# A change to a kernel

A Trainium2 kernel in Tile for eight cores. Each change is traced through the code before it is run; then its result is given, and at the end why.

## The inputs

From the reference program:

~~~python
D_MODEL = 1024
BATCH = 1
SEQ = 1024
DEPTH = 1
MIX_WIDTH = D_MODEL
RET_HEADS = 4
RET_DK = MIX_WIDTH // (2 * RET_HEADS)
RET_DV = MIX_WIDTH // (2 * RET_HEADS)
RET_WIDTH = RET_HEADS * RET_DV
RET_CHUNK = 128
DIFF_HEADS = 4
DIFF_DQK = MIX_WIDTH // (4 * DIFF_HEADS)
DIFF_DV = 2 * DIFF_DQK
DIFF_WIDTH = DIFF_HEADS * DIFF_DV
Q_BLOCK = 128
IN_SPLITS = [RET_HEADS * RET_DK, RET_HEADS * RET_DK, RET_WIDTH, RET_WIDTH,
             DIFF_HEADS * 2 * DIFF_DQK, DIFF_HEADS * 2 * DIFF_DQK, DIFF_WIDTH]
IN_COLS = sum(IN_SPLITS)
IN_OFFSETS = [int(o) for o in np.cumsum(IN_SPLITS)[:-1]]
PEER_HEADS = 8
PEER_TOPK = 16
N_KEYS = 128
N_EXPERTS = N_KEYS * N_KEYS
PEER_DQ = 256
PEER_TOKEN_BLOCK = 128
RMS_EPS = 1e-6
NEG_INF = -1e30
kernel_name = "hybrid_retnet_diffattn_peer"
_drawn_inputs = setup_float32
def setup_float32(seed: int = 0) -> dict:
    key = jax.random.key(0)
    ks = jax.random.split(key, 13)
    f = jnp.float32
    x = jax.random.normal(ks[0], (BATCH, SEQ, D_MODEL), f)
    norm_mix_g = 1.0 + 0.02 * jax.random.normal(ks[1], (DEPTH, D_MODEL), f)
    w_in = jax.random.normal(ks[2], (DEPTH, D_MODEL, IN_COLS), f) * D_MODEL ** -0.5
    diff_lambda = 0.1 * jax.random.normal(ks[3], (DEPTH, 4, DIFF_DQK), f)
    diff_subln_g = 1.0 + 0.02 * jax.random.normal(ks[4], (DEPTH, DIFF_DV), f)
    w_out = jax.random.normal(ks[5], (DEPTH, MIX_WIDTH, D_MODEL), f) * MIX_WIDTH ** -0.5
    norm_ffn_g = 1.0 + 0.02 * jax.random.normal(ks[6], (DEPTH, D_MODEL), f)
    peer_wq = jax.random.normal(ks[7], (DEPTH, D_MODEL, PEER_HEADS * PEER_DQ), f) * D_MODEL ** -0.5
    peer_subkeys = jax.random.normal(ks[8], (DEPTH, PEER_HEADS, 2, N_KEYS, PEER_DQ // 2), f) * (PEER_DQ // 2) ** -0.5
    peer_u = jax.random.normal(ks[9], (DEPTH, N_EXPERTS, D_MODEL), f) * D_MODEL ** -0.5
    peer_v = jax.random.normal(ks[10], (DEPTH, N_EXPERTS, D_MODEL), f) * PEER_TOPK ** -0.5
    final_norm_g = 1.0 + 0.02 * jax.random.normal(ks[11], (D_MODEL,), f)
    return {"x": x, "norm_mix_g": norm_mix_g, "w_in": w_in, "diff_lambda": diff_lambda,
            "diff_subln_g": diff_subln_g, "w_out": w_out, "norm_ffn_g": norm_ffn_g,
            "peer_wq": peer_wq, "peer_subkeys": peer_subkeys, "peer_u": peer_u,
            "peer_v": peer_v, "final_norm_g": final_norm_g}
def setup_float32(seed=0):
    import zlib
    import numpy as np
    out = dict(_drawn_inputs(seed))
    spreads = {}
    factors = {'diff_lambda': 7.069, 'diff_subln_g': 4.006, 'norm_ffn_g': 9.808, 'final_norm_g': 8.041}
    for name, (base, spread) in spreads.items():
        noise = np.random.default_rng([zlib.crc32(name.encode()), seed]).standard_normal(out[name].shape)
        drawn = base * np.exp(spread * noise) if base else spread * noise
        out[name] = __import__('jax').numpy.asarray(drawn.astype(out[name].dtype))
    for name, factor in factors.items():
        out[name] = (out[name] * factor).astype(out[name].dtype)
    return out
def setup_inputs():
    return {k: jnp.asarray(v).astype(jnp.bfloat16) for k, v in setup_float32(0).items()}
~~~

## The kernel

This version passes the check below. Parts that the changes do not touch are left out, as marked.

~~~python
from contextlib import ExitStack
import numpy as np
import ml_dtypes
import concourse.bass as bass
import concourse.tile as tile
from concourse import mybir
from concourse.replica_groups import get_hbm_peer
F32 = mybir.dt.float32
F16 = mybir.dt.float16
BF = mybir.dt.bfloat16
U16 = mybir.dt.uint16
OP = mybir.AluOpType
AF = mybir.ActivationFunctionType
AX = mybir.AxisListType
GROUPS = [list(range(8))]
SEG = [16 // (a + 1) for a in range(16)]
START = np.cumsum([0] + SEG)[:16]
NCAND = sum(SEG)
BIGNEG = -3.0e38
def input_shard_spec():
    return {}
def _tables():
    r = np.arange(128)
    m = np.arange(128)
    dmask = np.zeros((8, 128, 2, 4, 128), np.float64)
# ... lines 26 to 45 left out
    return dict(
        dmask=dmask.astype(np.float16),
# ... lines 48 to 53 left out
        ones=np.ones((128, 128), np.float16),
        idf=np.eye(128).astype(np.float16),
        idb=np.eye(128).astype(ml_dtypes.bfloat16),
        iotax=np.broadcast_to(np.arange(128)[None, :, None], (128, 128, 16)).astype(np.float16),
        dec=np.broadcast_to(dec[None], (128, dec.size)).astype(np.float16),
    )
def kernel(tc, ins, outs):
# ... lines 61 to 64 left out
    ET = mybir.EngineType
# ... lines 66 to 68 left out
    V, S, G, T = nc.vector, nc.scalar, nc.gpsimd, nc.tensor
    K = 1024
    def xchg(dst, src, stream, rearrange=None, repeat=None):
        with tc.collective(replica_groups=GROUPS, shared_outs=[dst], sems=1, stream=stream) as cc:
            (recv,) = cc.sems
            inc = cc.remote_dma_broadcast_einops(dst, src, remote_sem=recv, rearrange=rearrange, repeat=repeat)
            cc.wait_inc(recv, inc, acquire=[dst])
    with ExitStack() as es:
        cst = es.enter_context(tc.sbuf_pool(name="cst", bufs=1))
        big = es.enter_context(tc.sbuf_pool(name="big", bufs=1))
        sm = es.enter_context(tc.sbuf_pool(name="sm", bufs=3))
        ph = ExitStack()
        pools = [ph.enter_context(tc.psum_pool(name="psA1", bufs=3)), ph.enter_context(tc.psum_pool(name="psB1", bufs=2))]
        def bt(shape, dt, off, name):
            return big.tile(shape, dt, offset=int(off), name=name)
        def pa(shape, dt, name):
            return pools[0].tile(shape, dt, name=name, tag="a")
        def pb(shape, dt, name):
            return pools[1].tile(shape, dt, name=name, tag="b")
        idf = cst.tile([128, 128], F16, name="idf")
        idb = cst.tile([128, 128], BF, name="idb")
        gmix = cst.tile([128, 8], BF, name="gmix")
        gffn = cst.tile([128, 8], BF, name="gffn")
        xt = [bt([128, 2, 1024], BF, (96 + 4 * q) * K, f"x{q}") for q in range(2)]
        xv = x[0].rearrange("(i e two r) d -> e two r i d", e=2, two=2, r=64)
        def load_x(hf):
            for e in range(2):
                nc.sync.dma_start(
                    out=xt[hf][64 * e:64 * e + 64, :, :],
                    in_=xv[e, bass.ds(spar, 1), :, 2 * hf:2 * hf + 2, :].rearrange("o r i d -> (o r) i d"))
# ... lines 99 to 104 left out
        def load_w(s):
            nc.sync.dma_start(out=wdst[s], in_=wv[s, :, :, bass.ds(shead, 1), :].rearrange("p k o c -> p k (o c)"))
        nc.scalar.dma_start(out=idb[:], in_=tab["idb"][:, :])
        nc.scalar.dma_start(out=gmix[:], in_=ins["norm_mix_g"][0].rearrange("(k p) -> p k", p=128), allow_slow_non_contiguous=True)
        wrm = cst.tile([128, 1], F32, name="wrm")
        G.memset(wrm[:], 0.0)
        S.activation(out=wrm[:], in_=wrm[:], func=AF.Exp)
        ones = cst.tile([128, 128], F16, name="ones")
        load_x(0)
# ... lines 114 to 116 left out
        load_w(1)
        nc.sync.dma_start(out=ones[:], in_=tab["ones"][:, :])
        load_w(4)
        load_w(0)
# ... lines 121 to 133 left out
        negh = cst.tile([128, 16], F32, name="negh")
# ... lines 135 to 147 left out
        for z in (2, 6, 3):
            load_w(z)
        dmask = bt([128, 2, 4, 128], F16, 126 * K, "dmask")
        dl = cst.tile([128, 4, 64], BF, name="dl")
        gsub = cst.tile([128, 128], BF, name="gsub")
        def load_misc():
            first = nc.sync.dma_start(out=dl[:], in_=ins["diff_lambda"][0:1, :, :].to_broadcast([128, 4, 64]))
            nc.sync.dma_start(out=gsub[:], in_=ins["diff_subln_g"][0:1, :].to_broadcast([128, 128]))
            nc.sync.dma_start(out=gffn[:], in_=ins["norm_ffn_g"][0].rearrange("(k p) -> p k", p=128), allow_slow_non_contiguous=True)
            nc.sync.dma_start(out=dmask[:], in_=tab["dmask"][bass.ds(spid, 1), :, :, :, :].rearrange("o p u d m -> (o p) u d m"))
            return first
        gmf = cst.tile([128, 8], F32, name="gmf")
        V.tensor_copy(out=gmf[:], in_=gmix[:])
        def pow_rstd(dst, n):
            G.tensor_tensor(out=dst, in0=dst, in1=negh[0:n, 0:dst.shape[1]], op=OP.pow)
        ss4 = cst.tile([128, 4], F32, name="ss4")
        rs4 = cst.tile([128, 4], F32, name="rs4")
        rs4h = cst.tile([128, 4], F32, name="rs4h")
        xT = bt([128, 8, 512], F16, 145 * K, "xT")
        rB = bt([128, 512], F32, 165 * K, "rB")
        wz = bt([128, 512], BF, 155 * K, "wz")
        V.memset(wz[:], 0.0)
        def warm(n):
            ps = pa([128, 512], F32, "warm")
            for _ in range(n):
                T.matmul(ps[:], wz[:, 0:128], wz[:], start=True, stop=True)
        def xpose(hf):
            for z in range(2):
                ps = (pb if hf == 0 else pa)([128, 4, 2, 128], BF, f"pt{hf}{z}")
                for k in range(4):
                    for j in range(2):
                        kt = 4 * z + k
                        T.transpose(ps[:, k, j, :], xt[hf][:, j, kt * 128:(kt + 1) * 128], idb[:])
                cols = slice(hf * 256, (hf + 1) * 256)
                if z == 0 or hf == 0:
                    V.tensor_tensor(out=xT[:, 4 * z:4 * z + 4, cols], in0=ps[:].rearrange("p k j m -> p k (j m)"), in1=gmf[:, 4 * z:4 * z + 4].unsqueeze(2).to_broadcast([128, 4, 256]), op=OP.mult)
                else:
                    for k in range(4):
                        S.activation(out=xT[:, 4 + k, cols], in_=ps[:, k, :, :].rearrange("p j m -> p (j m)"), func=AF.Copy, scale=gmf[:, 4 + k:5 + k])
        def norm_sq(js):
            for j in js:
                src = xt[j // 2][:, j % 2, :]
                junk = bt([128, 1024], BF, (167 + 2 * (j % 2)) * K, f"junk{j}")
                if j != 2:
                    S.activation(out=junk[:], in_=src, func=AF.Square, accum_out=ss4[:, j:j + 1])
                else:
                    V.scalar_tensor_tensor(out=junk[:], in0=src, scalar=1.0, in1=src, op0=OP.mult, op1=OP.mult, accum_out=ss4[:, j:j + 1])
        def norms():
            V.tensor_scalar(out=rs4[:], in0=ss4[:], scalar1=1.0 / 1024, scalar2=1e-6, op0=OP.mult, op1=OP.add)
            pow_rstd(rs4[:], 128)
            V.tensor_scalar(out=rs4h[:], in0=rs4[:], scalar1=0.5, scalar2=None, op0=OP.mult)
        def norm_rows():
            pr = pa([128, 4, 128], F32, "prB")
            for j in range(4):
                dg = sm.tile([128, 128], F16, name="dg", bufs=4)
                V.tensor_scalar(out=dg[:], in0=idf[:], scalar1=rs4[:, j:j + 1], scalar2=None, op0=OP.mult)
                T.matmul(pr[:, j, :], ones[:], dg[:], start=True, stop=True)
            S.activation(out=rB[:], in_=pr[:].rearrange("p j m -> p (j m)"), func=AF.Copy)
        kr = [bt([128, 512], F16, (135 + u) * K, f"kr{u}") for u in range(2)]
        qr = bt([128, 512], F16, 137 * K, "qr")
        sil = bt([128, 4, 128], F32, 143 * K, "sil")
        def proj_mm(s, kts, ps=None):
            if ps is None:
                ps = pa([128, 512], F32, "pp")
            for kt in kts:
                T.matmul(ps[:], win[s][:, kt, :], xT[:, kt, :], start=kt == 0, stop=kt == 7)
            return ps
        def proj_ev(s, ps):
            if s == 1:
                return V.tensor_tensor(out=kr[0][:], in0=ps[:], in1=rB[:], op=OP.mult)
            elif s == 0:
                V.tensor_tensor(out=qr[:], in0=ps[:], in1=rB[:], op=OP.mult)
            elif s == 5:
                V.tensor_tensor(out=kA[0][0:64, :], in0=ps[0:64, :], in1=rB[0:64, :], op=OP.mult)
                V.tensor_tensor(out=kB[0][64:128, :], in0=ps[64:128, :], in1=rB[64:128, :], op=OP.mult)
            else:
                V.scalar_tensor_tensor(out=qA[0:64, :], in0=ps[0:64, :], scalar=0.125, in1=rB[0:64, :], op0=OP.mult, op1=OP.mult)
                V.scalar_tensor_tensor(out=qB[64:128, :], in0=ps[64:128, :], scalar=0.125, in1=rB[64:128, :], op0=OP.mult, op1=OP.mult)
        def proj_vg(b):
            ps = pb([128, 384], F32, "pp")
            for kt in range(8):
                T.matmul(ps[:], xT[:, kt, b * 128:(b + 1) * 128], wvg[:, kt, :, :].rearrange("p s c -> p (s c)"), start=kt == 0, stop=kt == 7)
            vlast = S.activation(out=vv[0][:, b, :, 0:128], in_=ps[:, 0:256].rearrange("p (s c) -> p s c", s=2), func=AF.Copy, scale=rs4[:, b:b + 1])
            th = sm.tile([128, 128], F32, name="th", bufs=2)
            rg = sm.tile([128, 128], F32, name="rg", bufs=2)
            S.activation(out=th[:], in_=ps[:, 256:384], func=AF.Tanh, scale=rs4h[:, b:b + 1])
            V.tensor_scalar(out=rg[:], in0=ps[:, 256:384], scalar1=rs4[:, b:b + 1], scalar2=None, op0=OP.mult)
            V.scalar_tensor_tensor(out=sil[:, b, :], in0=th[:], scalar=1.0, in1=rg[:], op0=OP.add, op1=OP.mult)
            return vlast
        ysend = bt([128, 8, 2, 64], F16, 161 * K, "ysend")
        yrecv = bt([128, 2, 8, 64], F16, 163 * K, "yrecv")
        nlam = cst.tile([128, 1], F32, name="nlam")
        gsf = cst.tile([128, 128], F32, name="gsf")
        PT, smk = {}, {}
        halves = ((qA, kA, 96), (qB, kB, 32))
        def blk(i):
            return slice(i * 128, (i + 1) * 128)
        psS = {}
        def att_s(i, z):
            n = i + 1
            q_, k_, row = halves[z]
            ps = psS[i, z] = pa([128, 2, 512], F32, "psS")
            for u in range(2):
                if i:
                    T.matmul(ps[:, u, 0:i * 128], q_[:, blk(i)], k_[u][:, 0:i * 128], start=True, stop=True)
                T.matmul(ps[:, u, blk(i)], q_[:, blk(i)], k_[u][:, blk(i)], start=True, stop=False)
                T.matmul(ps[:, u, blk(i)], idb[:], causal[:, 0, u, :], start=False, stop=True)
            with nc.allow_low_precision("row max rounded to fp16"):
                V.tensor_reduce(out=nmw[z][i][:, row:row + 1], in_=ps[:, :, 0:n * 128], axis=AX.XY, op=OP.max, negate=True)
        def att_p(i, z):
            q_, k_, row = halves[z]
            pn = psS[i, z][:, 0, 0:128]
            T.matmul(pn, nmw[z][i][:], idf[:], start=True, stop=True)
            S.activation(out=q_[row:row + 1, blk(i)], in_=psS[i, z][row:row + 1, 0, 0:128], func=AF.Copy)
        def att_t(i, z):
            n = i + 1
            q_, k_, row = halves[z]
            ps = pa([128, 2, 4, 128], F32, "psT")
            for u in range(2):
                for kb in range(n):
                    T.matmul(ps[:, u, kb, :], k_[u][:, blk(kb)], q_[:, blk(i)], start=True, stop=kb != i)
                    if kb == i:
                        T.matmul(ps[:, u, kb, :], idb[:], causal[:, 1, u, :], start=False, stop=True)
            PT[i, z] = bt([128, 2, 4, 128], F16, (96 + 4 * i + 2 * z) * K, f"PT{i}{z}")
            S.activation(out=PT[i, z][:, :, 0:n, :], in_=ps[:, :, 0:n, :], func=AF.Exp)
        def att_r(i):
            n = i + 1
            smk[i] = bt([128, 2, 4, 128], F16, (145, 147, 167, 169)[i] * K, f"smk{i}")
            for u in range(2):
                ps = pb([128, 4, 128], F32, "pr")
                for kb in range(n):
                    T.matmul(ps[:, kb, :], kr[u][:, blk(kb)], qr[:, blk(i)], start=True, stop=True)
                V.tensor_tensor(out=smk[i][:, u, 0:n, :], in0=ps[:, 0:n, :], in1=dmask[:, u, 3 - i:4, :], op=OP.mult)
        po = {}
        pos = {}
        def att_av(i):
            late = i < 2
            po = (pa if late else pb)([128, 3, 130], F32, "po")
            kbs = [(u, kb) for u in range(2) for kb in range(i + 1)]
            for z in range(3):
                w = 129
                for t, (u, kb) in enumerate(kbs):
                    lhs = smk[i] if z == 0 else PT[i, z - 1]
                    T.matmul(po[:, z, 0:w], lhs[:, u, kb, :], vv[u][:, kb, min(z, 1), 0:w], start=t == 0, stop=t == len(kbs) - 1)
            if late:
                pos[i] = po
                return
            pos[i] = bt([128, 3, 130], F32, (112 + 2 * i) * K, f"pos{i}")
            if i % 2:
                S.activation(out=pos[i][:, :, 0:129], in_=po[:, :, 0:129], func=AF.Copy)
            else:
                V.tensor_copy(out=pos[i][:, :, 0:129], in_=po[:, :, 0:129])
        def att_norm(g):
            ssr = sm.tile([128, 2], F32, name="ssr", bufs=2)
            ssd = sm.tile([128, 2], F32, name="ssd", bufs=2)
            for j in (1, 0):
                jk = sm.tile([128, 128], F16, name="jk", bufs=2)
                S.activation(out=jk[:], in_=pos[2 * g + j][:, 0, 0:128], func=AF.Square, accum_out=ssr[:, j:j + 1])
            V.tensor_scalar(out=ssr[:], in0=ssr[:], scalar1=4.0 / 128, scalar2=4e-6, op0=OP.mult, op1=OP.add)
            pow_rstd(ssr[:], 128)
            dyl = {}
            for j in (1, 0):
                p_ = pos[2 * g + j]
                rz = sm.tile([128, 2], F32, name="rz", bufs=4)
                V.reciprocal(out=rz[:].unsqueeze(2), in_=p_[:, 1:3, 128:129])
                V.tensor_tensor(out=rz[:, 1:2], in0=rz[:, 1:2], in1=nlam[:], op=OP.mult)
                dy = dyl[j] = bt([128, 128], F32, (112 + 2 * j) * K, f"dy{j}")[:] if g == 0 else p_[:, 1, 0:128]
                V.tensor_scalar(out=dy, in0=p_[:, 1, 0:128], scalar1=rz[:, 0:1], scalar2=None, op0=OP.mult)
                V.scalar_tensor_tensor(out=dy, in0=p_[:, 2, 0:128], scalar=rz[:, 1:2], in1=dy, op0=OP.mult, op1=OP.add)
                jk2 = sm.tile([128, 128], F16, name="jk", bufs=2)
                V.scalar_tensor_tensor(out=jk2[:], in0=dy, scalar=1.0, in1=dy, op0=OP.mult, op1=OP.mult, accum_out=ssd[:, j:j + 1])
            V.tensor_scalar(out=ssd[:], in0=ssd[:], scalar1=1.0 / 128, scalar2=1e-6, op0=OP.mult, op1=OP.add)
            pow_rstd(ssd[:], 128)
            yy = sm.tile([128, 2, 2, 128], F16, name="yy", bufs=2)
            for j in range(2):
                i = 2 * g + j
                V.scalar_tensor_tensor(out=yy[:, 0, j, :], in0=pos[i][:, 0, 0:128], scalar=ssr[:, j:j + 1], in1=sil[:, i, :], op0=OP.mult, op1=OP.mult)
            for j in range(2):
                V.scalar_tensor_tensor(out=yy[:, 1, j, :], in0=dyl[j], scalar=ssd[:, j:j + 1], in1=gsf[:], op0=OP.mult, op1=OP.mult)
            return yy
        def att_yT(g, yy):
            pty = pb([128, 2, 2, 128], F16, "pty")
            for k in range(2):
                for j in range(2):
                    T.transpose(pty[:, k, j, :], yy[:, k, j, :], idf[:])
            return V.tensor_copy(out=ysend[:, 4 * g:4 * g + 4, :, :].rearrange("p (j s) k m -> p k j s m", j=2), in_=pty[:].rearrange("p k j (s m) -> p k j s m", s=2))
        uT = [bt([128, 8, 128], BF, 2 * K * (e + 4), f"uT{e}") for e in range(16)]
        uview = ins["peer_u"][0]
        un = {}
        def load_u(e1):
            un[e1] = bt([128, 1024], BF, (155, 157, 159, 171, 173, 175, 177, 179, 181, 155, 157, 165, 167, 169, 171, 173)[e1] * K, f"un{e1}")
            return nc.sync.dma_start(out=un[e1][:], in_=uview[bass.ds(spid * 2048 + e1 * 128, 128), :])
        def upose(e1, eng=None):
            pt = pb([128, 8, 128], BF, "pu")
            for kt in range(8):
                T.transpose(pt[:, kt, :], un[e1][:, kt * 128:(kt + 1) * 128], idb[:])
            eng = eng or ("a" if e1 % 2 else "v")
            if eng == "a":
                S.activation(out=uT[e1][:], in_=pt[:], func=AF.Copy)
            else:
                V.tensor_copy(out=uT[e1][:], in_=pt[:])
        with tc.manual_schedule(engines={ET.PE}):
            warm(9)
            norm_sq((0, 1))
            xpose(0)
            xpose(1)
            norm_sq((2, 3))
            norms()
            warm(12)
        gfp = cst.tile([128, 128], BF, name="gfp")
        g8 = cst.tile([8, 128], BF, name="g8")
        rep8 = cst.tile([8, 128], BF, name="rep8")
        blk8 = cst.tile([128, 128], F32, name="blk8")
        blk4 = cst.tile([64, 64], F32, name="blk4")
        rep4 = cst.tile([4, 64], BF, name="rep4")
        g4 = cst.tile([4, 256], BF, name="g4")
        gfp4 = cst.tile([64, 256], BF, name="gfp4")
        gff = cst.tile([128, 8], F32, name="gff")
        ups = iter(range(16))
        def up(k=1, eng=None):
            for _ in range(k):
                upose(next(ups), eng)
        def after(inst, dep):
            tc.add_manual_dep(inst.ins, dep.ins.name, mybir.DependencyInfo(mybir.DependencyClass.Sync, mybir.DependencyReason.DATA), reason="bulk loads follow the key/value exchange")
        remote = [(kA[1][0:64, :], kA[0][0:64, :]), (kB[1][64:128, :], kB[0][64:128, :]), (kr[1][:], kr[0][:]), (vv[1][:], vv[0][:])]
        with tc.manual_schedule(engines={ET.PE, ET.SP}):
# ... lines 374 to 378 left out
            def load_q(kt):
                return nc.sync.dma_start(out=wqs[:, kt, :], in_=wq[0, kt * 128:(kt + 1) * 128, :])
            def load_wo(q):
                return nc.sync.dma_start(out=wo[:, 2 * q:2 * q + 2, :], in_=wov[:, 2 * q:2 * q + 2, :])
            xown = bt([128, 1024], BF, 153 * K, "xown")
# ... lines 384 to 389 left out
            U = [(3, 0), (3, 1), (2, 0), (2, 1), (1, 0), (1, 1), (0, 0), (0, 1)]
            with tc.collective(replica_groups=GROUPS, shared_outs=[d for d, _ in remote], sems=4, stream="kv") as cc:
                for arm in tc.SwitchCoreId([ET.Pool], n=128):
                    peer = get_hbm_peer(arm.pa)
                    for (d, s_), sem in zip(remote[:3], cc.sems):
                        cc.remote_dma(d, s_, remote_sem=sem, pid=peer.peer_pid, routing_id=peer.peer_routing_id, dma_engine_mask=peer.peer_dma_mask)
                for (d, s_), sem in zip(remote[:3], cc.sems):
                    cc.wait_inc(sem, 16, acquire=[d])
                proj_ev(4, proj_mm(4, range(8)))
                proj_ev(0, proj_mm(0, range(8)))
                after(load_misc(), kdone)
                for e1 in range(9):
                    load_u(e1)
                load_wo(0)
                lp = bt([128, 2, 64], F32, 183 * K, "lp")
                lsum = sm.tile([128, 2], F32, name="lsum")
                lex = sm.tile([128, 2], F32, name="lex")
                dl4 = dl[:].rearrange("p (a b) d -> p a b d", b=2)
                V.tensor_tensor(out=lp[:], in0=dl4[:, :, 0, :], in1=dl4[:, :, 1, :], op=OP.mult)
                V.tensor_reduce(out=lsum[:], in_=lp[:], axis=AX.X, op=OP.add)
                S.activation(out=lex[:], in_=lsum[:], func=AF.Exp)
                V.scalar_tensor_tensor(out=nlam[:], in0=lex[:, 1:2], scalar=-0.2, in1=lex[:, 0:1], op0=OP.add, op1=OP.subtract)
                V.tensor_scalar(out=gsf[:], in0=gsub[:], scalar1=0.8, scalar2=None, op0=OP.mult)
                V.tensor_copy(out=gff[:], in_=gffn[:])
                att_s(*U[0])
                att_s(*U[1])
                proj_vg(0)
                att_p(*U[0])
                att_t(*U[0])
                att_s(*U[2])
                proj_vg(1)
                att_p(*U[1])
                att_t(*U[1])
                att_s(*U[3])
                proj_vg(2)
                att_p(*U[2])
                att_t(*U[2])
                att_s(*U[4])
                vdone = proj_vg(3)
                for arm in tc.SwitchCoreId([ET.Pool], n=128):
                    peer = get_hbm_peer(arm.pa)
                    cc.remote_dma(vv[1][:], vv[0][:], remote_sem=cc.sems[3], pid=peer.peer_pid, routing_id=peer.peer_routing_id, dma_engine_mask=peer.peer_dma_mask)
                cc.wait_inc(cc.sems[3], 16, acquire=[vv[1][:]])
            after(load_wo(1), vdone)
            load_wo(2)
            load_wo(3)
            nc.sync.dma_start(out=g8[:], in_=ins["final_norm_g"][:].rearrange("(k c) -> k c", k=8))
            nc.sync.dma_start(out=rep8[:], in_=tab["rep8"][:, :])
            nc.sync.dma_start(out=blk8[:], in_=tab["blk8"][:, :])
            nc.sync.dma_start(out=blk4[:], in_=tab["blk4"][:, :])
            nc.sync.dma_start(out=rep4[:], in_=tab["rep4"][:, :])
            nc.sync.dma_start(out=g4[:], in_=ins["final_norm_g"][:].rearrange("(k c) -> k c", k=4))
            nc.sync.dma_start(out=skn[:], in_=ins["peer_subkeys"][0].rearrange("h s k d -> k (h s) d"))
            nc.sync.dma_start(out=xown[:], in_=x[0, bass.ds(spid * 128, 128), :])
            for kt in range(5):
                load_q(kt)
            att_p(*U[3])
            att_t(*U[3])
            att_s(*U[5])
            att_r(3)
            att_p(*U[4])
            att_t(*U[4])
            att_s(*U[6])
            att_r(2)
            att_p(*U[5])
            att_t(*U[5])
            att_s(*U[7])
            att_av(3)
            att_p(*U[6])
            att_t(*U[6])
            att_r(1)
            att_p(*U[7])
            att_t(*U[7])
            att_av(2)
            yy1 = att_norm(1)
            att_r(0)
            att_av(1)
            att_av(0)
            yy0 = att_norm(0)
            up(2)
            att_yT(1, yy1)
            up(2)
            ydone = att_yT(0, yy0)
            ph.close()
            pools[0] = es.enter_context(tc.psum_pool(name="psA", bufs=4))
            pools[1] = es.enter_context(tc.psum_pool(name="psB", bufs=4))
            after(load_q(5), ydone)
            load_q(6)
            load_q(7)
            for e1 in range(9, 16):
                load_u(e1)
        xchg(yrecv[:], ysend[:], "y", rearrange="R p S k m -> S p k R m")
        vt = [bt([128, 1024], BF, 2 * K * e, f"v{e}") for e in range(16)]
        def load_v(e1):
            nc.sync.dma_start(out=vt[e1][:], in_=ins["peer_v"][0][bass.ds(spid * 2048 + e1 * 128, 128), :])
        for e1 in range(4):
            load_v(e1)
        def skpose():
            for q in range(2):
                pt = pb([128, 8, 128], BF, "pu")
                for kt in range(8):
                    T.transpose(pt[:, kt, :], skn[:, q * 8 + kt, :], idb[:])
                V.tensor_copy(out=skT[:, q * 8:q * 8 + 8, :], in_=pt[:])
        with tc.manual_schedule(engines={ET.PE}):
            up(5)
            x2h = bt([128, 1024], F16, 150 * K, "x2h")
            sx = sm.tile([128, 3], F32, name="sx", bufs=1)
            n_sq = 0
            for hf in range(2):
                px = pa([128, 512], F32, "px")
                for kind in range(2):
                    for h in range(4):
                        kb = kind * 4 + h
                        T.matmul(px[:], yrecv[:, kind, 2 * h:2 * h + 2, :].rearrange("p r m -> p (r m)"), wo[:, kb, hf * 512:hf * 512 + 512], start=kb == 0, stop=kb == 7)
                for o_, w in (((0, 512),) if hf == 0 else ((0, 256), (256, 256))):
                    c = slice(hf * 512 + o_, hf * 512 + o_ + w)
                    V.tensor_tensor(out=x2h[:, c], in0=px[:, o_:o_ + w], in1=xown[:, c], op=OP.add)
                    jx = bt([128, w], F16, (144 + hf) * K + o_ * 2, f"jx{hf}{o_}")
                    S.activation(out=jx[:], in_=x2h[:, c], func=AF.Square, accum_out=sx[:, n_sq:n_sq + 1])
                    n_sq += 1
            skpose()
            up(2)
            rx = sm.tile([128, 1], F32, name="rx", bufs=1)
            V.tensor_scalar(out=sx[:, 0:1], in0=sx[:, 0:1], scalar1=1024e-6, scalar2=None, op0=OP.add)
            V.tensor_scalar(out=sx[:, 0:1], in0=sx[:, 0:1], scalar1=sx[:, 1:2], scalar2=None, op0=OP.add)
            V.tensor_scalar(out=rx[:], in0=sx[:, 2:3], scalar1=sx[:, 0:1], scalar2=1.0 / 1024, op0=OP.add, op1=OP.mult)
            pow_rstd(rx[:], 128)
            dgx = sm.tile([128, 128], F16, name="dg", bufs=4)
            V.tensor_scalar(out=dgx[:], in0=idf[:], scalar1=rx[:], scalar2=None, op0=OP.mult)
            xnT = cst.tile([128, 8, 128], F16, name="xnT")
            pxn = [pb([128, 4, 128], F32, "pxn") for _ in range(3)]
            slot = {4: (0, 0), 5: (0, 1), 6: (0, 2), 0: (1, 0), 1: (1, 1), 2: (1, 2), 3: (1, 3), 7: (2, 0)}
            for kt, (b, j) in slot.items():
                T.matmul(pxn[b][:, j, :], x2h[:, kt * 128:(kt + 1) * 128], dgx[:], start=True, stop=True)
            V.tensor_tensor(out=xnT[:, 0:4, :], in0=pxn[1][:], in1=gff[:, 0:4].unsqueeze(2).to_broadcast([128, 4, 128]), op=OP.mult)
            for kt in (4, 5, 6):
                S.activation(out=xnT[:, kt, :], in_=pxn[0][:, kt - 4, :], func=AF.Copy, scale=gff[:, kt:kt + 1])
            V.tensor_scalar(out=xnT[:, 7, :], in0=pxn[2][:, 0, :], scalar1=gff[:, 7:8], scalar2=None, op0=OP.mult)
            xall = bt([128, 8, 8, 128], F16, 96 * K, "xall")
            xchg(xall[:], xnT[:], "x", repeat="R p k t -> S p R k t")
            qT = bt([128, 16, 128], F16, 160 * K, "qT")
            Sc = bt([128, 16, 128], F32, 152 * K, "Sc")
            def q_mm(g):
                ps = pb([128, 4, 128], F32, "pq")
                for j in range(4):
                    hs = g * 4 + j
                    for kt in range(8):
                        T.matmul(ps[:, j, :], wqs[:, kt, hs * 128:(hs + 1) * 128], xnT[:, kt, :], start=kt == 0, stop=kt == 7)
                V.tensor_copy(out=qT[:, g * 4:g * 4 + 4, :], in_=ps[:])
            def s_mm(g):
                ps2 = pb([128, 4, 128], F32, "pq")
                for j in range(4):
                    hs = g * 4 + j
                    T.matmul(ps2[:, j, :], qT[:, hs, :], skT[:, hs, :], start=True, stop=True)
                S.activation(out=Sc[:, g * 4:g * 4 + 4, :], in_=ps2[:], func=AF.Copy)
            q_mm(0)
            x2T = bt([128, 8, 128], F16, 176 * K, "x2T")
            pgf = pb([128, 128], F32, "pgf")
            T.matmul(pgf[:], rep8[:], g8[:], start=True, stop=True)
            V.tensor_copy(out=gfp[:], in_=pgf[:])
            pgf4 = pb([64, 256], F32, "pgf4")
            T.matmul(pgf4[:], rep4[:], g4[:], start=True, stop=True)
            V.tensor_copy(out=gfp4[:], in_=pgf4[:])
            pxt = pb([128, 8, 128], F16, "pxt")
            for kt in range(8):
                T.transpose(pxt[:, kt, :], x2h[:, kt * 128:(kt + 1) * 128], idf[:])
            S.activation(out=x2T[:], in_=pxt[:], func=AF.Copy)
            for g in range(1, 4):
                q_mm(g)
                s_mm(g - 1)
                up(2 if g < 3 else 1)
            dec = bt([128, 736], F16, 183 * K - 384, "dec")
            nc.sync.dma_start(out=dec[:], in_=tab["dec"][:, :])
            iotax = bt([128, 128, 16], F16, 183 * K + 1536 - 384, "iotax")
            nc.sync.dma_start(out=iotax[:], in_=tab["iotax"][:, :, :])
            vals = bt([128, 16, 16], F32, 180 * K, "vals")
            idxs = cst.tile([128, 16, 16], U16, name="idxs")
            cand = bt([128, 8, NCAND], F32, 181 * K, "cand")
            ctop = cst.tile([128, 8, 16], F32, name="ctop")
            cpos = cst.tile([128, 8, 16], U16, name="cpos")
            W3 = cst.tile([128, 3, 8, 16], F16, name="W3")
            WT = cst.tile([128, 3, 128], F16, name="WT")
            def topk():
                for hs in range(16):
                    S2 = sm.tile([128, 128], F32, name="S2", bufs=2)
# ... lines 575 to 579 left out
                idf16 = sm.tile([128, 16, 16], F16, name="idf16", bufs=1)
# ... lines 581 to 583 left out
                for (a0, a1) in ((0, 1), (1, 2), (2, 3), (3, 4), (4, 5), (5, 8), (8, 16)):
                    n, na = SEG[a0], a1 - a0
                    o = int(START[a0])
                    V.tensor_tensor(
                        out=cand[:, :, o:o + n * na].rearrange("p h (a n) -> p h a n", a=na),
                        in0=vh[:, :, 0, a0:a1].unsqueeze(3).to_broadcast([128, 8, na, n]),
                        in1=vh[:, :, 1, 0:n].unsqueeze(2).to_broadcast([128, 8, na, n]),
                        op=OP.add)
                for h in range(8):
                    c2 = sm.tile([128, NCAND], F32, name="c2", bufs=2)
# ... lines 594 to 598 left out
                ce = sm.tile([128, 8, 16], F32, name="ce", bufs=1)
                V.tensor_tensor(out=ce[:], in0=ctop[:], in1=ctop[:, :, 0:1].to_broadcast([128, 8, 16]), op=OP.subtract)
                S.activation(out=ce[:], in_=ce[:], func=AF.Exp)
                csum = sm.tile([128, 8], F32, name="csum", bufs=1)
                V.tensor_reduce(out=csum[:], in_=ce[:], axis=AX.X, op=OP.add)
                crec = sm.tile([128, 8], F32, name="crec", bufs=1)
                V.reciprocal(out=crec[:], in_=csum[:])
                V.tensor_tensor(out=W3[:, 0, :, :], in0=ce[:], in1=crec[:].unsqueeze(2).to_broadcast([128, 8, 16]), op=OP.mult)
                pf = sm.tile([128, 8, 16], F16, name="pf", bufs=1)
                V.tensor_copy(out=pf[:], in_=cpos[:])
                d1 = sm.tile([128, 8, 15], F16, name="d1", bufs=1)
                V.tensor_tensor(out=d1[:], in0=ih[:, :, 0, 1:16], in1=ih[:, :, 0, 0:15], op=OP.subtract)
                startx = dec[:, 0:240].rearrange("p (a k) -> p a k", k=16)
                dstartx = dec[:, 240:480].rearrange("p (a k) -> p a k", k=16)
# ... lines 613 to 615 left out
                bsum = sm.tile([128, 8, 16], F16, name="bsum", bufs=1)
                isum = sm.tile([128, 8, 16], F16, name="isum", bufs=1)
                def b4(ap, n):
                    return ap.unsqueeze(1).to_broadcast([128, 8, n, 16])
                with nc.allow_low_precision("small exact integers"):
                    V.tensor_tensor(out=ge[:, :, 0:15, :], in0=pf[:].unsqueeze(2).to_broadcast([128, 8, 15, 16]), in1=b4(startx, 15), op=OP.is_ge)
                    V.tensor_tensor(out=tmp[:, :, 0:15, :], in0=ge[:, :, 0:15, :], in1=b4(dstartx, 15), op=OP.mult)
                    V.tensor_reduce(out=bsum[:], in_=tmp[:, :, 0:15, :].rearrange("p h a k -> p h k a"), axis=AX.X, op=OP.add)
                    V.tensor_tensor(out=bsum[:], in0=pf[:], in1=bsum[:], op=OP.subtract)
                    V.tensor_tensor(out=tmp[:, :, 0:15, :], in0=ge[:, :, 0:15, :], in1=d1[:].unsqueeze(3).to_broadcast([128, 8, 15, 16]), op=OP.mult)
                    V.tensor_reduce(out=isum[:], in_=tmp[:, :, 0:15, :].rearrange("p h a k -> p h k a"), axis=AX.X, op=OP.add)
                    V.tensor_tensor(out=W3[:, 1, :, :], in0=isum[:], in1=ih[:, :, 0, 0:1].to_broadcast([128, 8, 16]), op=OP.add)
                    V.tensor_tensor(out=ge[:], in0=bsum[:].unsqueeze(2).to_broadcast([128, 8, 16, 16]), in1=b4(iota16, 16), op=OP.is_equal)
                    V.tensor_tensor(out=tmp[:], in0=ge[:], in1=ih[:, :, 1, :].unsqueeze(3).to_broadcast([128, 8, 16, 16]), op=OP.mult)
                    V.tensor_reduce(out=W3[:, 2, :, :], in_=tmp[:].rearrange("p h a k -> p h k a"), axis=AX.X, op=OP.add)
            def wpose():
                ptw = pb([128, 3, 128], F16, "ptw")
                for q in range(3):
                    T.transpose(ptw[:, q, :], W3[:, q, :, :].rearrange("p h k -> p (h k)"), idf[:])
                V.tensor_copy(out=WT[:], in_=ptw[:])
            act = bt([128, 8, 16, 128], F16, 112 * K, "act")
            def u_mm(e1):
                for hf in range(2):
                    ps = pa([128, 512], F32, "pact")
                    for kt in range(8):
                        T.matmul(ps[:], uT[e1][:, kt, :], xall[:, :, kt, hf * 64:(hf + 1) * 64], start=kt == 0, stop=kt == 7)
                    S.activation(
                        out=act[:, 4 * hf:4 * hf + 4, e1, :].rearrange("p i (r t) -> p i r t", t=16),
                        in_=ps[:].rearrange("p (r i t) -> p i r t", r=8, i=4), func=AF.Gelu)
                if e1 + 4 < 16:
                    load_v(e1 + 4)
# ... lines 647 to 652 left out
            oview = out[0].rearrange("(r i a) (k c) -> i (a k) r c", r=8, i=8, c=128)
            gs, cc_ = {}, [None]
            def g_prep(i):
                tsl = slice(16 * i, 16 * i + 16)
                def bc(q):
                    return WT[:, q, tsl].unsqueeze(1).to_broadcast([128, 128, 16])
                A, B = oh[0][i % 2], oh[1][i % 2]
                V.tensor_tensor(out=A[:], in0=iotax[:], in1=bc(1), op=OP.is_equal)
                V.tensor_tensor(out=A[:], in0=A[:], in1=bc(0), op=OP.mult)
                V.tensor_tensor(out=B[:], in0=iotax[:], in1=bc(2), op=OP.is_equal)
                gs[i] = bt([128, 8, 16, 16], F16, (88, 92, 88, 92, 32, 36, 88, 92)[i] * K, f"gs{i}")
            def g_tq(i, tq):
                A, B = oh[0][i % 2], oh[1][i % 2]
                gsv = gs[i][:].rearrange("p s e t -> p (s e) t")
                pg = pb([128, 4, 128], F32, "pg")
                for tt in range(4):
                    T.matmul(pg[:, tt, :], B[:, :, tq * 4 + tt], A[:, :, tq * 4 + tt], start=True, stop=True)
                S.activation(out=gsv[:, :, tq * 4:tq * 4 + 4], in_=pg[:].rearrange("p t e -> p e t"), func=AF.Copy)
            def g_send(i):
                cc = cc_[0]
                inc = cc.remote_dma_broadcast_einops(gdst[i][:], gs[i][:], remote_sem=cc.sems[i], rearrange="R p S e t -> S p R e t")
                cc.wait_inc(cc.sems[i], inc, acquire=[gdst[i][:]])
            def g_mul(i):
                for eh in range(2):
                    av = act[:, i, eh * 8:eh * 8 + 8, :].rearrange("p e (r t) -> p e r t", t=16)
                    V.tensor_tensor(out=av, in0=av, in1=gdst[i][:, :, eh * 8:eh * 8 + 8, :].rearrange("p r e t -> p e r t"), op=OP.mult)
            def v_mm(i):
                os_ = bt([128, 8, 16, 8], F16, (96 + 2 * (i % 2)) * K, f"os{i}")
                def evac(po, d0, n, eng):
                    src = po[:, 0:n, :].rearrange("p k (s t) -> p k s t", t=16)
                    dst = os_[:, :, :, d0:d0 + n].rearrange("p s t k -> p k s t")
                    if eng:
                        V.tensor_copy(out=dst, in_=src)
                    else:
                        S.activation(out=dst, in_=src, func=AF.Copy)
# ... lines 688 to 733 left out
            def r_sq(i):
# ... lines 735 to 741 left out
                sf = sm.tile([n, 1], F32, name=f"sf{w}", bufs=2)
# ... lines 743 to 746 left out
            def r_out(i):
# ... lines 748 to 753 left out
                rf = sm.tile([n, 1], F32, name=f"rf{w}", bufs=2)
# ... lines 755 to 759 left out
            def r_send(i):
                fo = fin[i]
                cc = cc_[0]
                inc = cc.remote_dma_broadcast_einops(frecv[i][:], fo[:], remote_sem=cc.sems[16 + i], repeat="R p c -> S p R c")
                cc.wait_inc(cc.sems[16 + i], inc, acquire=[frecv[i][:]])
                nc.sync.dma_start(out=oview4[i] if i == 7 else oview[i], in_=frecv[i][:])
# ... lines 766 to 792 left out
~~~

## The check

Each version is built for the chip and then run in the instruction-level simulator with its race detector on. The run must end, and the outputs must be finite and agree with the reference within bounds. A version can fail by a data race, a semaphore race, a deadlock, NaN or inf, wrong values, a read of memory that it has not written, or a refusal by the build. The simulator fills memory that was never written with NaN and refuses most reads of bytes that still belong to an earlier tile. Tile gives a tile its slot at its first write; tiles of one tag take their slots in the order in which the code first writes them, while other ready work may be reordered; a deadlock over slots is found when the kernel is built. The race detector takes semaphore waits and drains, with what follows from them, as order. Queue order serves between TensorE's matmuls and transposes, except in the row-tile case below; on another engine it does not order a compute instruction's write after an earlier compute instruction's read, whatever the distance. It also counts as data races, when nothing orders them, two engines on one PSUM bank and 32-partition quadrant, reads included; two matmuls from different row tiles of one tiling mode into one bank and quadrant; and two Pool instructions in which different Q7 cores both read or both write the same 16 partitions, the cores being counted from each operand's start partition. A wait on an engine's compute instruction covers its earlier compute instructions. Most reads of SBUF or PSUM bytes last written under another tensor's name are refused, padding included.

## Change 1, to the kernel above

~~~diff
--- before.py
+++ after.py
@@ -300,6 +300,7 @@
         def att_norm(g):
             ssr = sm.tile([128, 2], F32, name="ssr", bufs=2)
             ssd = sm.tile([128, 2], F32, name="ssd", bufs=2)
+            tr = {}
             for j in (1, 0):
                 jk = sm.tile([128, 128], F16, name="jk", bufs=2)
                 S.activation(out=jk[:], in_=pos[2 * g + j][:, 0, 0:128], func=AF.Square, accum_out=ssr[:, j:j + 1])
@@ -312,16 +313,24 @@
                 V.reciprocal(out=rz[:].unsqueeze(2), in_=p_[:, 1:3, 128:129])
                 V.tensor_tensor(out=rz[:, 1:2], in0=rz[:, 1:2], in1=nlam[:], op=OP.mult)
                 dy = dyl[j] = bt([128, 128], F32, (112 + 2 * j) * K, f"dy{j}")[:] if g == 0 else p_[:, 1, 0:128]
-                V.tensor_scalar(out=dy, in0=p_[:, 1, 0:128], scalar1=rz[:, 0:1], scalar2=None, op0=OP.mult)
+                if g:
+                    S.activation(out=dy, in_=p_[:, 1, 0:128], func=AF.Copy, scale=rz[:, 0:1])
+                else:
+                    V.tensor_scalar(out=dy, in0=p_[:, 1, 0:128], scalar1=rz[:, 0:1], scalar2=None, op0=OP.mult)
                 V.scalar_tensor_tensor(out=dy, in0=p_[:, 2, 0:128], scalar=rz[:, 1:2], in1=dy, op0=OP.mult, op1=OP.add)
                 jk2 = sm.tile([128, 128], F16, name="jk", bufs=2)
-                V.scalar_tensor_tensor(out=jk2[:], in0=dy, scalar=1.0, in1=dy, op0=OP.mult, op1=OP.mult, accum_out=ssd[:, j:j + 1])
+                if g:
+                    S.activation(out=jk2[:], in_=dy, func=AF.Square, accum_out=ssd[:, j:j + 1])
+                else:
+                    V.scalar_tensor_tensor(out=jk2[:], in0=dy, scalar=1.0, in1=dy, op0=OP.mult, op1=OP.mult, accum_out=ssd[:, j:j + 1])
             V.tensor_scalar(out=ssd[:], in0=ssd[:], scalar1=1.0 / 128, scalar2=1e-6, op0=OP.mult, op1=OP.add)
             pow_rstd(ssd[:], 128)
             yy = sm.tile([128, 2, 2, 128], F16, name="yy", bufs=2)
-            for j in range(2):
+            for j in (1, 0):
                 i = 2 * g + j
-                V.scalar_tensor_tensor(out=yy[:, 0, j, :], in0=pos[i][:, 0, 0:128], scalar=ssr[:, j:j + 1], in1=sil[:, i, :], op0=OP.mult, op1=OP.mult)
+                tr = bt([128, 128], F32, (112 + 2 * j) * K + 1024, f"tr{j}") if g == 0 else pos[i][:, 0, 0:128]
+                S.activation(out=tr[:] if g == 0 else tr, in_=pos[i][:, 0, 0:128], func=AF.Copy, scale=ssr[:, j:j + 1])
+                G.tensor_tensor(out=yy[:, 0, j, :], in0=tr[:] if g == 0 else tr, in1=sil[:, i, :], op=OP.mult)
             for j in range(2):
                 V.scalar_tensor_tensor(out=yy[:, 1, j, :], in0=dyl[j], scalar=ssd[:, j:j + 1], in1=gsf[:], op0=OP.mult, op1=OP.mult)
             return yy
@@ -346,7 +355,7 @@
                 S.activation(out=uT[e1][:], in_=pt[:], func=AF.Copy)
             else:
                 V.tensor_copy(out=uT[e1][:], in_=pt[:])
-        with tc.manual_schedule(engines={ET.PE}):
+        with tc.manual_schedule(engines={ET.PE, ET.Activation, ET.DVE}):
             warm(9)
             norm_sq((0, 1))
             xpose(0)
@@ -401,38 +410,21 @@
                 for e1 in range(9):
                     load_u(e1)
                 load_wo(0)
-                lp = bt([128, 2, 64], F32, 183 * K, "lp")
-                lsum = sm.tile([128, 2], F32, name="lsum")
-                lex = sm.tile([128, 2], F32, name="lex")
-                dl4 = dl[:].rearrange("p (a b) d -> p a b d", b=2)
-                V.tensor_tensor(out=lp[:], in0=dl4[:, :, 0, :], in1=dl4[:, :, 1, :], op=OP.mult)
-                V.tensor_reduce(out=lsum[:], in_=lp[:], axis=AX.X, op=OP.add)
-                S.activation(out=lex[:], in_=lsum[:], func=AF.Exp)
-                V.scalar_tensor_tensor(out=nlam[:], in0=lex[:, 1:2], scalar=-0.2, in1=lex[:, 0:1], op0=OP.add, op1=OP.subtract)
-                V.tensor_scalar(out=gsf[:], in0=gsub[:], scalar1=0.8, scalar2=None, op0=OP.mult)
-                V.tensor_copy(out=gff[:], in_=gffn[:])
                 att_s(*U[0])
                 att_s(*U[1])
-                proj_vg(0)
-                att_p(*U[0])
-                att_t(*U[0])
-                att_s(*U[2])
-                proj_vg(1)
-                att_p(*U[1])
-                att_t(*U[1])
-                att_s(*U[3])
-                proj_vg(2)
-                att_p(*U[2])
-                att_t(*U[2])
-                att_s(*U[4])
-                vdone = proj_vg(3)
+                for n in range(4):
+                    att_p(*U[n])
+                    vdone = proj_vg(n)
+                    att_t(*U[n])
+                    if n < 3:
+                        att_s(*U[n + 2])
                 for arm in tc.SwitchCoreId([ET.Pool], n=128):
                     peer = get_hbm_peer(arm.pa)
                     cc.remote_dma(vv[1][:], vv[0][:], remote_sem=cc.sems[3], pid=peer.peer_pid, routing_id=peer.peer_routing_id, dma_engine_mask=peer.peer_dma_mask)
                 cc.wait_inc(cc.sems[3], 16, acquire=[vv[1][:]])
-            after(load_wo(1), vdone)
+            load_wo(1)
             load_wo(2)
-            load_wo(3)
+            after(load_wo(3), vdone)
             nc.sync.dma_start(out=g8[:], in_=ins["final_norm_g"][:].rearrange("(k c) -> k c", k=8))
             nc.sync.dma_start(out=rep8[:], in_=tab["rep8"][:, :])
             nc.sync.dma_start(out=blk8[:], in_=tab["blk8"][:, :])
@@ -443,32 +435,42 @@
             nc.sync.dma_start(out=xown[:], in_=x[0, bass.ds(spid * 128, 128), :])
             for kt in range(5):
                 load_q(kt)
-            att_p(*U[3])
-            att_t(*U[3])
             att_s(*U[5])
+            att_p(*U[4])
             att_r(3)
-            att_p(*U[4])
             att_t(*U[4])
             att_s(*U[6])
+            att_p(*U[5])
             att_r(2)
-            att_p(*U[5])
             att_t(*U[5])
             att_s(*U[7])
+            lp = bt([128, 2, 64], F32, 183 * K, "lp")
+            lsum = sm.tile([128, 2], F32, name="lsum")
+            lex = sm.tile([128, 2], F32, name="lex")
+            dl4 = dl[:].rearrange("p (a b) d -> p a b d", b=2)
+            V.tensor_tensor(out=lp[:], in0=dl4[:, :, 0, :], in1=dl4[:, :, 1, :], op=OP.mult)
+            V.tensor_reduce(out=lsum[:], in_=lp[:], axis=AX.X, op=OP.add)
+            S.activation(out=lex[:], in_=lsum[:], func=AF.Exp)
+            V.scalar_tensor_tensor(out=nlam[:], in0=lex[:, 1:2], scalar=-0.2, in1=lex[:, 0:1], op0=OP.add, op1=OP.subtract)
+            V.tensor_scalar(out=gsf[:], in0=gsub[:], scalar1=0.8, scalar2=None, op0=OP.mult)
+            V.tensor_copy(out=gff[:], in_=gffn[:])
+            att_p(*U[6])
             att_av(3)
-            att_p(*U[6])
             att_t(*U[6])
+            att_p(*U[7])
             att_r(1)
-            att_p(*U[7])
+            att_av(2)
             att_t(*U[7])
-            att_av(2)
+            att_r(0)
             yy1 = att_norm(1)
-            att_r(0)
             att_av(1)
             att_av(0)
             yy0 = att_norm(0)
-            up(2)
+            up(1, "a")
+            warm(5)
             att_yT(1, yy1)
-            up(2)
+            up(1, "a")
+            warm(6)
             ydone = att_yT(0, yy0)
             ph.close()
             pools[0] = es.enter_context(tc.psum_pool(name="psA", bufs=4))
@@ -491,7 +493,7 @@
                     T.transpose(pt[:, kt, :], skn[:, q * 8 + kt, :], idb[:])
                 V.tensor_copy(out=skT[:, q * 8:q * 8 + 8, :], in_=pt[:])
         with tc.manual_schedule(engines={ET.PE}):
-            up(5)
+            up(4)
             x2h = bt([128, 1024], F16, 150 * K, "x2h")
             sx = sm.tile([128, 3], F32, name="sx", bufs=1)
             n_sq = 0
@@ -508,7 +510,7 @@
                     S.activation(out=jx[:], in_=x2h[:, c], func=AF.Square, accum_out=sx[:, n_sq:n_sq + 1])
                     n_sq += 1
             skpose()
-            up(2)
+            up(3)
             rx = sm.tile([128, 1], F32, name="rx", bufs=1)
             V.tensor_scalar(out=sx[:, 0:1], in0=sx[:, 0:1], scalar1=1024e-6, scalar2=None, op0=OP.add)
             V.tensor_scalar(out=sx[:, 0:1], in0=sx[:, 0:1], scalar1=sx[:, 1:2], scalar2=None, op0=OP.add)
@@ -557,7 +559,7 @@
             for g in range(1, 4):
                 q_mm(g)
                 s_mm(g - 1)
-                up(2 if g < 3 else 1)
+                up((3, 2, 2)[g - 1])
             dec = bt([128, 736], F16, 183 * K - 384, "dec")
             nc.sync.dma_start(out=dec[:], in_=tab["dec"][:, :])
             iotax = bt([128, 128, 16], F16, 183 * K + 1536 - 384, "iotax")
~~~

### Trace

1. The diff, in order.
   - `att_norm`: for g=1, `dy` and its square sum go to ScalarE. The retention product becomes a ScalarE scale into `tr` (new tiles at 113K and 115K for g=0, in place in `pos` for g=1) plus a GpSimd multiply with `sil`. An unused `tr = {}` appears.
   - First `manual_schedule`: Activation and DVE added.
   - Attention loop: the `lp`/`nlam`/`gsf`/`gff` block moves later, and `att_p`/`proj_vg`/`att_t`/`att_s` are re-ordered (tag "a", 3 slots; tag "b", 2).
   - `load_wo`: the manual dependency moves from quarter 1 to quarter 3.
   - Second half: `att_p` before `att_r`/`att_av`, `att_r(0)` before `att_norm(1)`.
   - Before the y exchange: `up(2)` twice becomes `up(1, "a")`, `warm(5)`, `up(1, "a")`, `warm(6)`.
   - Later `up` counts: 4, 3, then 3, 2, 2.

2. `att_norm` operands. Does GpSimd touch PSUM? For g=0, `pos[0]` and `pos[1]` are PSUM tiles (`late = i < 2`), but only `S.activation` reads them; `G.tensor_tensor` reads `tr`, `sil` and writes `yy`. With g=1, `pos[2]`, `pos[3]` come from `bt(...)`, so `tr` is SBUF. The Trainium skill page on PSUM bars GpSimd from it, and these operands comply.

3. `att_norm` overlap. `dy0` is 112K to 112.5K, `tr0` 113K to 113.5K, `dy1` 114K, `tr1` 115K to 115.5K; `pos2` begins at 116K, and the last PT tile ends at 112K. These do not meet. In place for g=1, column group 0 of `pos` is squared by ScalarE, then scaled by ScalarE after `ssr` exists; group 1 becomes `dy`, group 2 is read only. Element n is written from element n, so values hold.

4. First block, in program order. ScalarE runs squares 0 and 1, the four copies of `xpose(1)` z=1, then square 3. DVE runs the `xpose` products, square 2, and the `V.tensor_scalar` instructions of `norms`. `junk2` reuses 167K after `junk0`, whose only writer is an earlier ScalarE instruction with no later dependence. Tag "a": warm, two `xpose(1)` tiles, then warm again takes the first slot. No circular order appears.

5. Tag "a" in the new loop. S(U0)=a1, S(U1)=a2, T(U0)=a3, S(U2)=a4 in the slot freed after `att_p(U0)`. T(U1)=a5 follows `att_p(U1)`, which ends a2. S(U3)=a6, T(U2)=a7, S(U4)=a8, T(U3)=a9. Then S(U5)=a10, `att_p(U4)` ends a8, T(U4)=a11. The last one, T(U7), follows `att_p(U7)`. At most two score tiles wait at once, so three slots suffice. Each U index 0 to 7 has one S, P and T: S is issued for 0,1 / 2,3,4 / 5,6,7 and P/T for 0 to 3 / 4 to 7.

6. Are the inputs of `att_av` ready in the new order? `att_av(3)` needs U0, U1 and `smk[3]`; `att_av(2)` needs U2, U3 and `smk[2]`, both earlier. `att_av(1)` and `att_av(0)` come after T(U7) and `att_r(0)`. `nlam` and `gsf` are written before `att_norm(1)`, `gff` before its use. The offset 183K of `lp` could meet `skn` or `wqs`, whose declarations are left out; no conclusion is drawn there.

7. `load_wo`: the dependency is still on `vdone`, now `proj_vg(3)` of the last trip, whose producers do not need `wo`. All four quarters are still loaded. It closes.

8. `up` counts: 1+1+4+3+3+2+2 = 16, matching `iter(range(16))`. `load_u(14)` at 171K waits for `upose(3)` and `load_u(15)` at 173K for `upose(4)`; both now lie in `up(4)` (experts 2 to 5), which precedes the first use of `yrecv` on PE. No cycle there.

9. The two new `warm` calls. `warm` issues `T.matmul(ps[:], wz[:, 0:128], wz[:], ...)`. Who owns the bytes of `wz` by then? `wz = bt([128, 512], BF, 155 * K, "wz")` is 512 × 2 = 1,024 bytes, 155K to 156K. `load_u` places `un[0]` at the first entry of its tuple, 155K, with 1024 × 2 = 2,048 bytes, 155K to 157K. The two overlap on all of `wz`.

10. In the kernel before the change, printed calls of `warm` are `warm(9)` and `warm(12)`, both ahead of `load_u(0)`, so `wz` was finished before `un[0]` took the space. Now `warm(5)` and `warm(6)` read it after `load_u(0)`, and nothing in the diff moves or rewrites `wz`.

11. Following the waits: a tile is released only after all its accessors, and `wz` now has `warm(6)` as its last. `un[0]` gets its bytes at its first write, the DMA of `load_u(0)`, which therefore needs the release of `wz`. `warm(5)` follows `up(1, "a")` on PE, whose schedule is manual. That `up` is `upose(0)`, which reads `un[0][:, kt * 128:(kt + 1) * 128]`. So the load waits for `wz`, `wz` waits for `warm(5)` and `warm(6)`, these stand behind `upose(0)` on PE, and `upose(0)` waits for the load.

12. Could another order break the ring? PE is in the manual set, so `warm(5)` cannot move ahead of `upose(0)`; SP is manual too, so `load_u(0)` stands where it is and everything after it, `load_wo(0)` onward, is held. The second tile at 155K, `un[9]`, comes later and gives no way out. If the bytes were instead handed over early, `warm(5)` would read bytes last written under the name `un0`, a refused read.

13. The `warm` PSUM tile itself is harmless: `po` of blocks 1 and 0 holds two "a" slots, and the third serves `warm(5)`; the next follows in order on PE.

14. Weighing: the arithmetic, slots and engine legality of the rest close on the printed lines. The ring over 155K is present on every schedule, since PE and SP orders are fixed, and is met when slots are assigned at build. A refused read of foreign bytes is the lesser alternative. The forecast is a deadlock between `un[0]` and `wz`.

Verdict before the run: it deadlocks (chance of passing: 4 in 100).

### Result

The version deadlocked.

~~~text
concourse.bass_interp.DeadlockException: Deadlock detected!
Tile un0_769 (needed by I-770, InstDMACopy from kernel.py::348) is waiting for a slot of tag 'offset=158720 bytes=2048 bufs=1 align_bytes=32' of pool 'big' (bufs=1); live tiles on the bytes of that tag's free slots: wz_196.
If tiles on the same bytes must be live at the same time, give one of them other bytes, for example with offset= or a larger ring window.
Core 0, ins I-772, InstDMACopy from kernel.py::348 deadlocked waiting for instruction I-770, InstDMACopy from kernel.py::348 to start in instruction I-772
Core 0, ins I-774, InstDMACopy from kernel.py::348 deadlocked waiting for instruction I-772, InstDMACopy from kernel.py::348 to start in instruction I-774
Core 0, ins I-787, InstDMACopy from kernel.py::391 deadlocked waiting for instruction I-786, InstDMACopy from kernel.py::348 to start in instruction I-787
Core 0, ins I-1074, InstDMACopy from kernel.py::391 deadlocked waiting for instruction I-787, InstDMACopy from kernels/tile_own_
~~~

## Trying a fix

Steps 9 to 11 found this. Offset 158720 is 155K; un0_769, 2048 bytes, awaits live wz_196; I-770 is the load_u(0) copy, and the cut message's later lines queue behind it. The late warm calls need operands whose last use closes no ring; un[0] is already there.

~~~diff
--- before.py
+++ after.py
@@ -168,8 +168,9 @@
         wz = bt([128, 512], BF, 155 * K, "wz")
         V.memset(wz[:], 0.0)
-        def warm(n):
+        def warm(n, src=None):
+            src = wz if src is None else src
             ps = pa([128, 512], F32, "warm")
             for _ in range(n):
-                T.matmul(ps[:], wz[:, 0:128], wz[:], start=True, stop=True)
+                T.matmul(ps[:], src[:, 0:128], src[:, 0:512], start=True, stop=True)
         def xpose(hf):
             for z in range(2):
@@ -468,8 +469,8 @@
             yy0 = att_norm(0)
             up(1, "a")
-            warm(5)
+            warm(5, un[0])
             att_yT(1, yy1)
             up(1, "a")
-            warm(6)
+            warm(6, un[0])
             ydone = att_yT(0, yy0)
             ph.close()
~~~

wz again ends with warm(12), so load_u(0) gets its bytes. un[0] is read longer, but load_u(9) stands behind ydone on SP, after warm(6). No space is added and the products are never read. The remaining risk is a fault hidden so far: lp at 183K is now first written after the skn and wqs loads, whose offsets are left out; Sc now waits for upose(9) and upose(10). Chance of passing: 66 in 100.

The patched version passed the check.

The run confirms the repair in the simulator, not on a chip: with `warm(12)` again the last printed read of `wz`, the build ends, and neither the moved `lp` nor the new `up` counts hid a second fault. `Sc`, 152K to 160K, overlaps `un[9]` and `un[10]` in both versions, so it had to wait for `upose(9)` and `upose(10)` before the change too; what is new is that on PE they now stand behind the matmuls of `s_mm(0)`. The patch cures the fault for the check and gives up no part of the change; `load_u(9)` already stood behind `ydone`. Giving `wz` bytes of its own would be another place to mend, untested.

## Why change 1 failed

Two rules decide the case. Tiles on the same bytes may not be live together, and a tile stays live until its last access (message and code); `manual_schedule` fixes the orders of PE and SP (code). Before the change, both printed `warm` calls stood ahead of `load_u(0)`, so `wz` had no reader left when `un[0]` took its bytes.

On a chip. The build stops while the instructions are being ordered, so no program exists and nothing reaches a chip.

The trace in hindsight. The forecast was right. Step 9 decided it, by setting `wz` against the first entry of `load_u`'s offsets; step 11 closed the ring.

Three small false steps. Step 1: "`dy` and its square sum go to ScalarE"; only the first scaling of `dy` and the square do, and the combining `V.scalar_tensor_tensor` stays on DVE. Step 2: "only `S.activation` reads them"; for g=0 VectorE reads these PSUM tiles too, through `p_` in `V.reciprocal`, `V.tensor_scalar` and `V.scalar_tensor_tensor`, though GpSimd indeed does not. Step 12: "everything after it, `load_wo(0)` onward"; `load_u(1)` to `load_u(8)` come first, and the message shows I-772, a copy from the same line as I-770, held directly behind it.

The doubt in step 6 over `lp` at 183K, left open on left-out declarations, is settled in simulation: the patched version keeps that move and passes.

To carry over. When a change adds a late read of an old tile at a fixed offset, look for a later tile whose bytes overlap it, and check whether the new read must wait, through a manual engine order, a data dependency or a chain of both, for an instruction that needs that later tile.
